# A change to a kernel

A Trainium2 kernel in Tile. Each change is traced through the code before it is run; then its result is given, and at the end why.

## The inputs

From the reference program:

~~~python
D_MODEL = 1024
BATCH = 1
SEQ = 256
DEPTH = 2
N_META = 16
BLOCK = 128
PAD = BLOCK - N_META
ROPE_THETA = 10000.0
NORM_EPS = 1e-6
MASK_VALUE = -1e30
MLA_HEADS = 8
MLA_Q_LORA = 256
MLA_KV_LORA = 128
MLA_NOPE = 64
MLA_ROPE = 32
MLA_V = 64
MLA_QK = MLA_NOPE + MLA_ROPE
SB_HEADS = 8
SB_HEAD_DIM = 64
DIFF_HEADS = 4
DIFF_HEAD_DIM = 64
DIFF_V_DIM = 2 * DIFF_HEAD_DIM
N_BRANCHES = 3
MLA_OUT = MLA_HEADS * MLA_V
SB_OUT = SB_HEADS * SB_HEAD_DIM
DIFF_QK = DIFF_HEADS * 2 * DIFF_HEAD_DIM
DIFF_OUT = DIFF_HEADS * DIFF_V_DIM
BRANCH_WIDTH = MLA_OUT + SB_OUT + DIFF_OUT
D_FF = 4 * D_MODEL
IN_SIZES = (MLA_Q_LORA, MLA_KV_LORA, MLA_ROPE,
            SB_OUT, SB_OUT, SB_OUT,
            DIFF_QK, DIFF_QK, DIFF_OUT,
            N_BRANCHES * D_MODEL)
IN_COLS = sum(IN_SIZES)
MOBA_HEAD_DIM = 128
MOBA_HEADS = D_MODEL // (2 * MOBA_HEAD_DIM)
MOBA_BLOCK = 256
MOBA_TOPK = 3
MOBA_QBLOCK = 32
GLA_DV = 128
GLA_HEADS = D_MODEL // (2 * GLA_DV)
GLA_DK = GLA_DV // 2
def setup_inputs(seed=0):
    out = dict(first_inputs(seed))
    for name, value in second_inputs(seed + 1).items():
        if name != "x":
            out[name + "_2"] = value
    return out
def setup_inputs(seed=0):
    import zlib
    import numpy as np
    out = dict(_drawn_inputs(seed))
    spreads = {}
    factors = {'mla_cq_norm_g': 8.0,
     'mla_ckv_norm_g': 6.136,
     'mla_q_norm_g': 8.0,
     'mla_k_norm_g': 7.693,
     'diff_q_norm_g': 3.447,
     'diff_k_norm_g': 3.57,
     'diff_out_norm_g': 3.11,
     'gate_b': 6.011,
     'rpe_bias_2': 10.772,
     'ev_gk_b_2': 8.0,
     'ev_norm_2': 27.923,
     'od_a_log_2': 3.989,
     'od_norm_2': 34.313}
    for name, (base, spread) in spreads.items():
        noise = np.random.default_rng([zlib.crc32(name.encode()), seed]).standard_normal(out[name].shape)
        drawn = base * np.exp(spread * noise) if base else spread * noise
        out[name] = __import__('jax').numpy.asarray(drawn.astype(out[name].dtype))
    for name, factor in factors.items():
        out[name] = (out[name] * factor).astype(out[name].dtype)
    return out
~~~

## The kernel

This version passes the check below. Parts that the changes do not touch are left out, as marked.

~~~python
import math
from contextlib import ExitStack
import numpy as np
import concourse.bass as bass
import concourse.tile as tile
from concourse import mybir
F32 = mybir.dt.float32
F32R = mybir.dt.float32r
BF16 = mybir.dt.bfloat16
I32 = mybir.dt.int32
AF = mybir.ActivationFunctionType
ALU = mybir.AluOpType
AX = mybir.AxisListType
PSUM = bass.MemoryType.PSUM
MUL, ADD, SUB, MAX = ALU.mult, ALU.add, ALU.subtract, ALU.max
LNEXP, EXPTANH, SILU = "natural_log_exp_and_others", "exp_and_others", "silu_and_others"
TABLED = (AF.Exp, AF.Ln, AF.Tanh, AF.Silu)
D = 1024
KD = 8
T = 272
S = 256
NM = 16
NEG = -1e30
EPS = 1e-6
ALPHA = float(4 ** 0.25)
NX = 28
# ... lines 27 to 36 left out
def constants():
    f = np.float32
    eye = np.eye(128, dtype=f)
# ... lines 40 to 60 left out
    for d, nm in ((32, "32"), (64, "64")):
        half = d // 2
        inv = np.exp(f(-math.log(10000.0)) * (f(2.0) * np.arange(half, dtype=f) / f(d))).astype(f)
        ang = (pos[:, None] * inv[None, :]).astype(f)
        cs, sn = np.cos(ang).T, np.sin(ang).T
        c["cos" + nm] = np.tile(np.concatenate([cs, cs], 0), (128 // d, 1)).astype(f)
        c["sin" + nm] = np.tile(np.concatenate([sn, sn], 0), (128 // d, 1)).astype(f)
    q, kk = np.meshgrid(np.arange(16), np.arange(16), indexing="ij")
    mm = np.where(kk <= q, f(0), f(NEG))
# ... lines 70 to 77 left out
    on = np.zeros((128, 240), f)
# ... lines 79 to 86 left out
    sq = np.zeros((128, 10, 8), f)
# ... lines 88 to 95 left out
def rpe_onehot():
# ... lines 97 to 101 left out
    oh = np.zeros((32, 384), f)
# ... lines 103 to 105 left out
def constants2():
    f = np.float32
    c = {}
    k, j = np.meshgrid(np.arange(128), np.arange(128), indexing="ij")
    c["ident"] = np.eye(128, dtype=f)
    c["ones"] = np.ones((128, 128), f)
    same = k // 64 == j // 64
    c["cum"] = np.where(same & (k <= j), f(1), f(0))
    c["bd64"] = np.where(same, f(1), f(0))
    sl = np.zeros((128, 31), f)
    sl[:, 15] = 1
    c["selrow"] = sl
    c["iota1"] = np.tile(np.arange(1, 129, dtype=f), (128, 1))
    for n in (1, 2, 4):
        c["iotap%d" % n] = (np.arange(128) % (128 // n) + 1).astype(f)[:, None]
    c["iota0"] = np.tile(np.arange(64, dtype=f), (128, 1))
    key = np.maximum(NF - np.arange(64), 0) * 1e6 - np.arange(64)
    c["keyr"] = np.tile(key.astype(f), (128, 1))
    c["keyc"] = np.concatenate([key, key]).astype(f)[:, None]
    c["iotax"] = np.tile(np.arange(NX, dtype=f), (128, 1))
    c["offx"] = np.tile(64 * (np.arange(NX, dtype=f) + 1), (128, 1))
    c["offxp"] = (64 * (np.arange(128) + 1)).astype(f)[:, None]
    ee = np.zeros((128, 2), f)
    ee[:, 0] = np.arange(128)
    ee[:, 1] = 1
    c["ecol"] = ee
    tri = np.where(np.arange(8)[None, :] < np.arange(8)[:, None], f(1), f(0)).reshape(1, 64)
    c["gtri"] = np.tile(tri, (128, 1))
    return c
def constants_even():
    f = np.float32
    k, j = np.meshgrid(np.arange(128), np.arange(128), indexing="ij")
    same = k // 64 == j // 64
    c = {}
    c["cum16"] = np.where(same & (k <= j), f(1 / 16), f(0))
    c["suf16"] = np.where(same & (k > j), f(1 / 16), f(0))
    c["anti"] = np.where(k + j == 127, f(1), f(0))
    m = np.zeros((128, 384), f)
    m[:32] = rpe_onehot()
    c["rpeoh"] = m
    m = np.zeros((128, 384), f)
    m[:, :127] = NEG
    c["rpemask"] = m
# ... lines 149 to 172 stand in the diff
    for n, a in d.items():
        off[n] = (o, a.shape[1])
        o += a.shape[1]
    return off, o
CONST = constants()
MASKS = {n: CONST.pop(n) for n in ("mcaus", "mstrT", "mmeta", "mmetaT")}
CONST_OFF, CONST_W = pack(CONST)
MASK_OFF, MASK_W = pack(MASKS)
CONST2, CONSTE, CONSTO, MASKS2 = constants2(), constants_even(), constants_odd(), masks2()
SMALL2 = [("ada_b", 96), ("lmg", 16), ("lmb", 16), ("lfg", 16), ("lfb", 16), ("gkb", 2), ("evn", 1),
          ("conv", 96), ("odn", 1), ("alog", 1), ("dtb", 1), ("rb", 128), ("rpe", 4), ("gkw", 256)]
def layout2(f, o):
    def t2(a):
        return np.concatenate([colvec(a[l]) for l in range(2)], 1)
    def rows(a, r0, n):
        m = np.zeros((128, a.shape[1]), np.float32)
        m[r0:r0 + n] = a
        return m
    d = {
# ... lines 192 to 194 left out
        "conv": f["od_conv_w_2"][0].reshape(4, 24, 128).transpose(2, 1, 0).reshape(128, 96),
        "odn": f["od_norm_2"][0][:, None],
        "alog": rows(f["od_a_log_2"][0][:, None], 32, 8), "dtb": rows(f["od_dt_bias_2"][0][:, None], 32, 8),
        "rb": np.tile(f["moe_router_b_2"].reshape(1, 128), (128, 1)),
        "rpe": rows(f["rpe_bias_2"], 0, 32), "gkw": rows(f["ev_gk_w2_2"][0], 0, 16),
    }
    o["small2"] = np.concatenate([d[n] for n, _ in SMALL2], 1)
# ... lines 202 to 205 left out
    o["ada_w"] = f["ada_w_2"].transpose(0, 2, 1).reshape(2, 24, 2, 128, 1024).transpose(0, 1, 3, 2, 4)
# ... lines 207 to 211 left out
    ba = np.zeros((1024, 128), np.float32)
# ... lines 213 to 225 left out
def prep(i):
# ... lines 227 to 234 left out
    pt = [w[:, :, offs[n]:offs[n + 1]] for n in range(10)]
    kr4 = np.concatenate([pt[2]] * 4, -1)
    pt[9] = pt[9].reshape(2, 1024, 3, 8, 128).transpose(0, 1, 3, 2, 4).reshape(2, 1024, 3072)
# ... lines 238 to 251 left out
    sm = []
    for l in range(2):
        qg, kg = f["mla_q_norm_g"][l], f["mla_k_norm_g"][l]
# ... lines 255 to 269 left out
SM_W = sum(n for _, n in SM_NAMES)
class Prog:
# ... lines 272 to 274 left out
    def mm(self, out, lhsT, rhs, start=True, stop=True, **k):
        self.nc.tensor.matmul(out, lhsT=lhsT, rhs=rhs, start=start, stop=stop, skip_group_check=True, **k)
    def act(self, out, src, func, **k):
        i = self.nc.scalar.activation(out, src, func, **k).ins
        if func in TABLED and not self.tc.in_control_flow:
            if self.cur_set:
                self.after(i, self.cur_set)
            self.in_set.append(i)
# ... lines 283 to 285 left out
    def act_set(self, name):
        p = self.nc.scalar.preload_act_table_set(name).ins
        for i in self.in_set or ([self.cur_set] if self.cur_set else []):
            self.after(p, i)
        self.cur_set, self.in_set = p, []
    def split(self, hi, lo, src):
        self.act(hi, src, AF.Copy)
        self.nc.vector.tensor_tensor(lo, src, hi.bitcast(F32), op=SUB)
    def wload(self, src, n):
# ... lines 295 to 297 left out
        hi = self.p_whl.tile([128, 1024], F32R, name="whi")
        lo = self.p_whl.tile([128, 1024], F32R, name="wlo")
        self.split(hi[:, :n], lo[:, :n], raw[:, :n])
        return hi, lo
    def lin(self, ps, w, xh, xl, nk, first=True, last=True):
        hi, lo = w
# ... lines 304 to 309 left out
    def rsq(self, out, ps, scale, newton=False, eps=EPS):
        nc = self.nc
        n = [ps.shape[0], ps.shape[1]]
        if not newton:
            self.act(out, ps, AF.Ln, scale=scale, bias=self.eps[:n[0]])
            self.act(out, out, AF.Exp, scale=-0.5)
            return
        v = self.p_tmp.tile([128, T], F32, name="rs_v", tag="t")[:n[0], :n[1]]
        if isinstance(eps, float):
            nc.vector.tensor_scalar(v, ps, scale, eps, op0=MUL, op1=ADD)
        else:
            nc.vector.scalar_tensor_tensor(v, ps, scale, eps, op0=MUL, op1=ADD)
        self.rsqrt(out, v)
# ... lines 323 to 326 left out
        self.act(y, y, AF.Exp, scale=-0.5)
# ... lines 328 to 369 left out
    def pools1(self, ctx):
        nc, ap = self.nc, self.ap
        P = lambda *a, **k: self.pool(ctx, *a, **k)
# ... lines 373 to 388 left out
        self.ps_mm = P("psmm", 2, space=PSUM)
        self.ps_s = P("pss", 1, space=PSUM)
# ... lines 391 to 393 left out
        sm = self.p_c.tile([128, 2 * SM_W], F32, name="sm")
        nc.scalar.dma_start(out=sm, in_=ap["small"])
        self.c = self.load_consts(self.p_c, "cst", CONST)
        self.sm = []
# ... lines 398 to 405 left out
        nc.vector.tensor_copy(self.identb, self.c["ident"])
        self.mb = self.load_masks(self.p_c, self.p_wraw, "masks", MASKS)
# ... lines 408 to 410 left out
        nc, one = self.nc, self.p_one
        hh = one.tile([128, KD, T], F32R, name="hh")
        hl = one.tile([128, KD, T], F32R, name="hl")
        ss = self.ps_s.tile([128, 512], F32, name="s")[:, :N]
# ... lines 415 to 419 left out
            sq = self.p_tmp3.tile([128, T], F32, name="sq")[:, :N]
# ... lines 421 to 431 left out
                nc.tensor.transpose(ps[:, c * 128:(c + 1) * 128], src[:, c, t * 128:(t + 1) * 128], self.c["ident"])
# ... lines 433 to 435 left out
        ps = self.ps_s.tile([128, 512], F32, name="s")
# ... lines 437 to 439 left out
            nc.tensor.transpose(ps[:n, c * 128:(c + 1) * 128], z[:, c, g * n:(g + 1) * n], self.c["ident"])
# ... lines 441 to 446 left out
        per = 128 // dv
# ... lines 448 to 451 left out
    def block1(self, l):
        nc, c, sm = self.nc, self.c, self.sm[l]
        ap = self.ap
        last = l == 1
        N = S if last else T
        one, tmp, tmp3 = self.p_one, self.p_tmp, self.p_tmp3
        hh, hl, ms = self.scaled(sm["ln1"], T)
        epv = one.tile([128, T], F32, name="epv")
        nc.vector.tensor_scalar(epv, ms, EPS, None, op0=MUL)
        rs = one.tile([128, T], F32, name="rs")
        self.rsqrt(rs, ms)
        ps = self.ps_s.tile([128, 512], F32, name="s")[:, :4]
# ... lines 464 to 470 left out
        def proj(what, j, n):
            w = self.wload(ap["w_in"][l, first[what] + j].rearrange("p k c -> p (k c)"), 1024)
            ps = self.ps_mm.tile([128, 512], F32, name="mm")[:, :n]
            self.lin(ps, w, lambda k: hh[:, k, :n], lambda k: hl[:, k, :n], KD)
            return ps
# ... lines 476 to 480 left out
                sq = tmp3.tile([128, T], F32, name="sq")[:, :n]
# ... lines 482 to 498 left out
        tiles = [(0, 128), (128, 128)] + ([] if last else [(256, 16)])
# ... lines 500 to 508 left out
                sq = tmp3.tile([128, T], F32, name="sq")
# ... lines 510 to 512 left out
                sq = tmp3.tile([128, T], F32, name="sq")[:, :N]
# ... lines 514 to 532 left out
                def spread(h, n):
                    ps = self.ps_s.tile([128, 512], F32, name="s")[:, :T]
                    w = 128 // n
                    for i in range(n):
                        self.mm(ps[w * i:w * i + w], c["ident"][q.row, q.row.start + h + i:q.row.start + h + i + 1].to_broadcast([8, w]), rk)
                    return ps
# ... lines 539 to 552 left out
        bank = self.ps_q.tile([128, 512], F32, name="k")
# ... lines 554 to 570 left out
        vA = one.tile([128, 4, T], F32, name="vT")
        wu = self.wload(ap["w_ukv"][l], 1024)
        for j in range(8):
            ps = self.ps_mm.tile([128, 512], F32, name="mm")[:, :T]
# ... lines 575 to 586 left out
            ps = self.ps_mm.tile([128, 512], F32, name="mm")[:, :N]
# ... lines 588 to 598 left out
        spread = sa.keys(96)
# ... lines 600 to 707 left out
                    s2 = tmp3.tile([128, T], F32, name="sq")[:, :N]
# ... lines 709 to 738 left out
                ps = self.ps_mm.tile([128, 512], F32, name="mm")[:, :N]
# ... lines 740 to 752 left out
        spread = sd.keys(64)
# ... lines 754 to 758 left out
        vC = one.tile([128, 4, T], F32, name="vT")
# ... lines 760 to 766 left out
        ps = self.ps_s.tile([128, 512], F32, name="s")[:, :2]
# ... lines 768 to 776 left out
        sq = self.p_qk.tile([128, 4, T], F32, name="sbq", tag="q")
        for j in range(4):
            nc.vector.scalar_tensor_tensor(sq[:, j, :N], proj("sbq", j, N), 0.125, rs[:, :N], op0=MUL, op1=MUL)
        vB = one.tile([128, 4, T], F32, name="vT")
# ... lines 781 to 846 left out
            ps = self.ps_mm.tile([128, 512], F32, name="mm")[:, :N]
            self.lin(ps, w, lambda k: mh[:, k, :N], lambda k: ml[:, k, :N], KD)
            nc.vector.tensor_tensor(self.xT[:, m, :N], self.xT[:, m, :N], ps, op=ADD)
        hh, hl, ms = self.scaled(sm["ln2"], N)
# ... lines 851 to 857 left out
                ps = self.ps_mm.tile([128, 512], F32, name="mm")[:, :N]
                self.lin(ps, w, lambda k: hh[:, k, :N], lambda k: hl[:, k, :N], KD)
                rl = tmp3.tile([128, T], F32, name="rl", tag="f")[:, :N]
# ... lines 861 to 866 left out
                ps = self.ps_mm.tile([128, 512], F32, name="mm")[:, :N]
# ... lines 868 to 872 left out
                f = tmp3.tile([128, T], F32, name="f2", tag="f")[:, :N]
# ... lines 874 to 888 left out
    def pools2(self, ctx, nw):
        P = lambda *a, **k: self.pool(ctx, *a, **k)
# ... lines 891 to 921 left out
    def layer_norm(self, t, g, b, bank, table=False):
        nc, ones = self.nc, self.c2["ones"]
        ps, ss = bank(), bank()
# ... lines 925 to 928 left out
            sq = self.p_tmp3.tile([128, T], F32, name="sq")[:, :S]
# ... lines 930 to 934 left out
        rs = self.p_tmp.tile([128, T], F32, name="lnr", tag="t")[:, :S]
# ... lines 936 to 944 left out
        hh = self.p_one.tile([128, KD, S], F32R, name="hh", tag="hh")
        hl = self.p_one.tile([128, KD, S], F32R, name="hl", tag="hl")
# ... lines 947 to 952 left out
        def proj(src):
            w = self.wload(src.rearrange("p k c -> p (k c)"), 1024)
            ps = self.ps_mm.tile([128, 512], F32, name="mm")[:, :S]
            self.lin(ps, w, lambda k: hh[:, k], lambda k: hl[:, k], KD)
            return ps
        return proj
    def mixer_out(self, l, w, oh, ol, tag="res"):
# ... lines 960 to 968 left out
            ps = self.ps_mm.tile([128, 512], F32, name="mm")[:, :S]
# ... lines 970 to 973 left out
    def gated_norm(self, o, w, gate, oh, ol):
        nc = self.nc
        sq = self.p_tmp3.tile([128, T], F32, name="sq")[:, :S]
        self.act(sq, o, AF.Square)
        ss = self.ps_s.tile([128, 512], F32, name="s")[:, :S]
        self.mm(ss, self.c2["ones"], sq)
        rs = self.p_tmp.tile([128, T], F32, name="gnr", tag="t")[:, :S]
        self.rsq(rs, ss, 1.0 / 128)
        of = self.p_tmp3.tile([128, T], F32, name="of", tag="f")[:, :S]
        nc.vector.scalar_tensor_tensor(of, o, w, rs, op0=MUL, op1=MUL)
        nc.vector.tensor_tensor(of, of, gate, op=MUL)
        self.split(oh, ol, of)
    def mixer_even(self, l):
        nc, ap, c, sm = self.nc, self.ap, self.c2, self.sm2
        with ExitStack() as ctx:
            self.pools2(ctx, 3)
            P = lambda *a, **k: self.pool(ctx, *a, **k)
# ... lines 991 to 993 left out
            one, tmp, tmp3 = self.p_one, self.p_tmp, self.p_tmp3
# ... lines 995 to 997 left out
            ident = c["ident"]
# ... lines 999 to 1009 left out
            proj = self.mixer_in(l)
            W = ap["ev_in"]
            silu = one.tile([128, 4, S], F32, name="silu")
# ... lines 1013 to 1016 left out
            qT = one.tile([128, 4, S], F32, name="qT")
            kT = one.tile([128, 4, S], F32, name="kT")
            vT = one.tile([128, 4, S], F32, name="vT")
# ... lines 1020 to 1027 left out
            def values(base):
                vT = one.tile([128, 4, S], F32, name="vT")
# ... lines 1030 to 1075 left out
            kend = one.tile([128, 2, S], F32, name="kend")
# ... lines 1077 to 1083 left out
            for t in range(2):
                ps = A()
                for h in range(4):
                    ts = slice(t * 128, (t + 1) * 128)
# ... lines 1088 to 1092 left out
            st = one.tile([128, 3, 4, 128], F32, name="st")
            nc.gpsimd.memset(st, 0.0)
            for i in range(3):
# ... lines 1096 to 1099 left out
                for h in range(4):
# ... lines 1101 to 1104 left out
                    else:
                        e = eb[p, h // 2, 64 * i + 63:64 * i + 64]
                        nc.vector.scalar_tensor_tensor(st[p, i, h], st[p, i - 1, h], e, kv[p, cs], op0=MUL, op1=ADD)
            oh = one.tile([128, KD, S], F32R, name="oh")
            ol = one.tile([128, KD, S], F32R, name="ol")
            for h in range(4):
# ... lines 1111 to 1113 left out
                for i in range(1, 4):
                    self.mm(o[:, 64 * i:64 * i + 64], st[:, i - 1, h], qe[:, h // 2, 64 * i:64 * i + 64], False, i == 3)
                self.gated_norm(o, sm["evn"], silu[:, h], oh[:, 4 + h], ol[:, 4 + h])
            for j in range(4):
                self.act(qT[:, j], proj(W[j]), AF.Copy, scale=128 ** -0.5)
            for j in range(4):
                nc.vector.tensor_copy(kT[:, j], proj(W[4 + j]))
            v = values(8)
            for h in range(4):
                Pt, rc = {}, {}
                for t in range(2):
                    n = 128 * (t + 1)
                    ps = A()[:, :n]
                    self.mm(ps, qT[:, h, t * 128:(t + 1) * 128], kT[:, h, :n], True, False)
# ... lines 1128 to 1130 left out
                    nc.vector.tensor_reduce(mx, ps, AX.X, MAX, negate=True)
                    e = p_P.tile([128, S], F32, name="e%d" % t)[:, :n]
                    s1 = tmp.tile([128, 1], F32, name="s1")
                    self.act(e, ps, AF.Exp, bias=mx, accum_out=s1)
                    nc.vector.reciprocal(s1, s1)
                    nc.vector.tensor_scalar(e, e, s1, None, op0=MUL)
                    Pt[t] = e
                ps = A()[:, :384]
                nc.tensor.transpose(ps[:, 0:128], Pt[0], ident)
                nc.tensor.transpose(ps[:, 128:256], Pt[1][:, 0:128], ident)
                nc.tensor.transpose(ps[:, 256:384], Pt[1][:, 128:256], ident)
                pt = p_P.tile([128, 384], F32, name="pt")
                self.act(pt, ps, AF.Copy)
                o = A()[:, :S]
                cs = slice(h * 128, (h + 1) * 128)
                self.mm(o, v[:, 0, cs], pt[:, 0:256], True, False)
                self.mm(o[:, 128:256], v[:, 1, cs], pt[:, 256:384], False, True)
                self.split(oh[:, h], ol[:, h], o)
# ... lines 1149 to 1154 stand in the diff
            self.ps_mm = P("psmm", 2, space=PSUM)
# ... lines 1156 to 1393 stand in the diff
        ident, m = c["ident"], self.modT[l]
        with ExitStack() as ctx:
            P = lambda *a, **k: self.pool(ctx, *a, **k)
            self.p_ew = P("ew", 12)
            p_r, one = P("rt", 1), P("mone", 1)
            p_x, p_d, p_h, p_y = P("xg", 2), P("dd", 2), P("hh", 2), P("yy", 2)
            ps_u, ps_b = P("psu", 2, space=PSUM), P("psb", 1, space=PSUM)
            ps_y, ps_c = P("psy", 2, space=PSUM), P("psc", 3, space=PSUM)
            A = lambda: ps_c.tile([128, 512], F32, name="o")
            bank = lambda: ps_y.tile([128, 512], F32, name="y")
            self.act_set(SILU)
            shared = self.eload([ap["sh"][l]])[0]
# ... lines 1406 to 1419 left out
            for t in range(2):
                for g in range(2):
                    ps = bank()
                    for j in range(4):
                        nc.tensor.transpose(ps[:, j * 128:(j + 1) * 128], h2[:, 4 * g + j, t * 128:(t + 1) * 128], ident)
                    cs = slice(g * 512, (g + 1) * 512)
                    self.split(hNh[:, t, cs], hNl[:, t, cs], ps)
# ... lines 1427 to 1464 left out
    def route(self, l, lg, p, A):
        nc, c, sm, mb = self.nc, self.c2, self.sm2, self.mb2
        v = nc.vector
        ident = c["ident"]
        R = {}
        til = lambda name, shape, dt=F32: p.tile(shape, dt, name=name)
        sc, sel = til("sc", [128, 2, 64]), til("sel", [128, 2, 64])
        f2 = lambda a: a.rearrange("p a b -> p (a b)")
        self.act(f2(sc), lg, AF.Tanh, scale=0.5)
        v.tensor_scalar(f2(sc), f2(sc), 0.5, 0.5, op0=MUL, op1=ADD)
# ... lines 1475 to 1479 left out
        gs, gm = til("gs", [128, 2, 8]), til("gm", [128, 2, 8])
        v.tensor_tensor(gs, m8[:, :, :, 0], m8[:, :, :, 1], op=ADD)
        gt, eq = til("gt", [128, 2, 8, 8]), til("eq", [128, 2, 8, 8])
        B = [128, 2, 8, 8]
# ... lines 1484 to 1488 left out
        v.tensor_scalar(gm, gm, 3.5, None, op0=ALU.is_lt)
# ... lines 1490 to 1498 left out
        M, W = til("M", [128, 2, 64]), til("W", [128, 2, 64])
        v.tensor_tensor(M, sel, rp, op=SUB)
        v.tensor_scalar(M, M, 2.5e30, None, op0=ALU.is_gt)
        v.tensor_tensor(W, sc, M, op=MUL)
# ... lines 1503 to 1510 left out
        ps = A()[:, :128]
# ... lines 1512 to 1515 left out
        v.scalar_tensor_tensor(f2(pp), ps, 1.0, f2(M), op0=ADD, op1=MUL)
        ps, pw = A()[:64, :S], A()[:64, :S]
        for t in range(2):
            ts = slice(t * 128, (t + 1) * 128)
# ... lines 1520 to 1525 left out
        ps = A()[:64, :2]
# ... lines 1527 to 1530 left out
        cnt, kc, kr = til("cnt", [64, 1]), til("kc", [64, 1]), til("kr", [64, 64])
# ... lines 1532 to 1535 left out
        v.scalar_tensor_tensor(kr, kr, kc, c["ones"][:64, :64], op0=ALU.is_gt, op1=MUL, accum_out=rank)
        v.tensor_scalar(Rm, c["iota0"][:64], rank, None, op0=ALU.is_equal)
        v.tensor_copy(Rb, Rm)
        ps = A()[:, :192]
# ... lines 1540 to 1555 left out
        ps = A()[:64, :2]
        self.mm(ps[:, 0:1], mb["ustr"][:64, :64], nb)
        st, en, Sx = til("st", [64, 1]), til("en", [64, 1]), til("Sx", [64, NX])
        v.tensor_copy(st, ps[:, 0:1])
        v.tensor_tensor(en, st, n, op=ADD)
        v.tensor_scalar(Sx, c["iotax"][:64], st, None, op0=ALU.is_ge)
        v.scalar_tensor_tensor(Sx, c["iotax"][:64], en, Sx, op0=ALU.is_lt, op1=MUL)
        v.scalar_tensor_tensor(st, st, 64.0, big, op0=MUL, op1=SUB)
        po = til("po", [64, S])
        v.tensor_scalar(po, ppT, st, None, op0=ADD)
        ps = A()[:, :2 * NX]
# ... lines 1567 to 1570 left out
        ps = A()
# ... lines 1572 to 1576 left out
        ps = A()[:1, :32]
# ... lines 1578 to 1585 left out
        ident = c["ident"]
# ... lines 1587 to 1625 left out
            C = p_h.tile([128, S], F32R, name="C")
# ... lines 1627 to 1669 left out
        two = [[(r, r + 1), (r + 2, r + 3)] for r in range(p, q, 4)]
# ... lines 1671 to 1746 left out
~~~

## The check

Each version is built for the chip and then run in the instruction-level simulator with its race detector on. The run must end, and the outputs must be finite and agree with the reference within bounds. A version can fail by a data race, a semaphore race, a deadlock, NaN or inf, wrong values, a read of memory that it has not written, or a refusal by the build. The simulator fills memory that was never written with NaN and refuses most reads of bytes that still belong to an earlier tile. Tile gives a tile its slot at its first write; tiles of one tag take their slots in the order in which the code first writes them, while other ready work may be reordered; a deadlock over slots is found when the kernel is built. The race detector takes semaphore waits and drains, with what follows from them, as order. Queue order serves between TensorE's matmuls and transposes, except in the row-tile case below; on another engine it does not order a compute instruction's write after an earlier compute instruction's read, whatever the distance. It also counts as data races, when nothing orders them, two engines on one PSUM bank and 32-partition quadrant, reads included; two matmuls from different row tiles of one tiling mode into one bank and quadrant; and two Pool instructions in which different Q7 cores both read or both write the same 16 partitions, the cores being counted from each operand's start partition. A wait on an engine's compute instruction covers its earlier compute instructions. Most reads of SBUF or PSUM bytes last written under another tensor's name are refused, padding included.

## Change 1, to the kernel above

~~~diff
--- before.py
+++ after.py
@@ -149,24 +149,23 @@
     return c
 def constants_odd():
     f = np.float32
-    k, j = np.meshgrid(np.arange(128), np.arange(128), indexing="ij")
+    k, j = np.meshgrid(np.arange(128) % 64, np.arange(64), indexing="ij")
     c = {}
-    lev = np.zeros((6, 128, 128), f)
     for n in range(6):
-        s = 1 << n
-        lev[n] = (k // (2 * s) == j // (2 * s)) & (k // s % 2 == 1) & (j // s % 2 == 0)
-    c["lev"] = lev.transpose(1, 0, 2).reshape(128, 768)
+        m = 1 << n
+        c["lev%d" % n] = ((k // (2 * m) == j // (2 * m)) & (k // m % 2 == 1) & (j // m % 2 == 0)).astype(f)
+    c["eye64"] = (k == j).astype(f)
     return c
 def masks2():
     f = np.float32
     k, j = np.meshgrid(np.arange(128), np.arange(128), indexing="ij")
-    same = k // 64 == j // 64
     c = {}
     c["ident"] = np.eye(128, dtype=f)
     c["ones"] = np.ones((128, 128), f)
     c["ustr"] = np.where(k < j, f(1), f(0))
-    c["mlow"] = np.where(same & (j < k), f(0), f(NEG))
-    c["mup"] = np.where(same & (j >= k), f(0), f(NEG))
+    k, j = np.meshgrid(np.arange(128) % 64, np.arange(64), indexing="ij")
+    c["mlow"] = np.where(j < k, f(0), f(NEG))
+    c["mup"] = np.where(j >= k, f(0), f(NEG))
     return c
 def pack(d):
     off, o = {}, 0
@@ -1149,6 +1148,7 @@
             self.mixer_out(l, ap["ev_out"], oh, ol)
     def mixer_odd(self, l):
         nc, ap, c, sm, mb = self.nc, self.ap, self.c2, self.sm2, self.mb2
+        v = nc.vector
         with ExitStack() as ctx:
             self.pools2(ctx, 3)
             P = lambda *a, **k: self.pool(ctx, *a, **k)
@@ -1156,238 +1156,250 @@
             self.ps_s = P("pss", 2, space=PSUM)
             self.ps_a = P("psa", 4, space=PSUM)
             one, tmp, tmp3 = self.p_one, self.p_tmp, self.p_tmp3
+            p_i = P("inv", 2)
             co = self.load_consts(one, "csto", CONSTO)
             A = lambda: self.ps_a.tile([128, 512], F32, name="a")
+            B = lambda: self.ps_s.tile([128, 512], F32, name="s")
+            til = lambda name, shape, dt=F32: one.tile(shape, dt, name=name)
             ident = c["ident"]
             W = ap["od_in"]
             proj = self.mixer_in(l)
-            bg = lambda name, tag=None: one.tile([128, KD, S], F32, name=name, tag=tag or name)
+            f2 = lambda a: a.rearrange("p a b -> p (a b)")
+            toks = lambda t: slice(t * 128, (t + 1) * 128)
             ps = proj(W[32])
-            br = one.tile([40, S], F32, name="br")
+            br, t1, lr, ea, gl = til("br", [40, S]), til("t1", [40, S]), til("lr", [40, S]), til("ea", [40, 1]), til("gl", [8, S])
             self.act(br[:8], ps[:8], AF.Copy)
             self.act(br[32:40], ps[32:40], AF.Identity, bias=sm["dtb"][32:40])
-            silu = bg("silu")
-            qT, kT, vT = bg("qT"), bg("kT"), bg("vT")
-            ss = self.ps_s.tile([128, 512], F32, name="s")[:16, :S]
-            def conv(j, dst):
-                ps = proj(W[j])
-                xp = tmp3.tile([128, 3 + S], F32, name="xp")
-                nc.vector.memset(xp[:, 0:3], 0.0)
-                self.act(xp[:, 3:3 + S], ps, AF.Copy)
-                a = tmp3.tile([128, T], F32, name="cv", tag="f")[:, :S]
-                w = sm["conv"][:, 4 * j:4 * j + 4]
-                nc.vector.tensor_scalar(a, xp[:, 0:S], w[:, 0:1], None, op0=MUL)
-                for i in range(1, 4):
-                    nc.vector.scalar_tensor_tensor(a, xp[:, i:i + S], w[:, i:i + 1], a, op0=MUL, op1=ADD)
-                self.act(dst, a, AF.Silu)
-            self.act_set(SILU)
-            for n, dst in ((0, qT), (1, kT)):
-                for h in range(8):
-                    conv(8 * n + h, dst[:, h])
-                    sq = tmp3.tile([128, T], F32, name="sq")[:, :S]
-                    self.act(sq, dst[:, h], AF.Square)
-                    r = 8 * n + h
-                    self.mm(ss, c["selrow"][:, 15 - r:31 - r], sq, r == 0, r == 15)
-            for h in range(8):
-                conv(16 + h, vT[:, h])
-            for h in range(8):
-                self.act(silu[:, h], proj(W[24 + h]), AF.Silu)
-            self.act_set(LNEXP)
-            t1 = one.tile([40, S], F32, name="t1")
-            lr = one.tile([40, S], F32, name="lr")
-            ea = one.tile([40, 1], F32, name="ea")
             for r in (slice(0, 8), slice(32, 40)):
                 self.act(t1[r], br[r], AF.Abs)
                 self.act(t1[r], t1[r], AF.Exp, scale=-1.0)
                 self.act(t1[r], t1[r], AF.Ln, bias=1.0)
-            nc.vector.scalar_tensor_tensor(lr[:8], br[:8], 0.0, t1[:8], op0=ALU.min, op1=SUB)
-            nc.vector.scalar_tensor_tensor(lr[32:40], br[32:40], 0.0, t1[32:40], op0=MAX, op1=ADD)
             self.act(ea[32:40], sm["alog"][32:40], AF.Exp)
-            nc.vector.tensor_scalar(ea[32:40], ea[32:40], -1.0, None, op0=MUL)
-            nc.vector.tensor_scalar(lr[32:40], lr[32:40], ea[32:40], None, op0=MUL)
-            gl = one.tile([8, S], F32, name="gl")
-            nc.vector.tensor_copy(gl, lr[32:40])
-            lb = one.tile([128, 2, 8], F32, name="lb")
-            gn = one.tile([128, 2, 8], F32, name="gn")
+            v.scalar_tensor_tensor(lr[:8], br[:8], 0.0, t1[:8], op0=ALU.min, op1=SUB)
+            v.scalar_tensor_tensor(lr[32:40], br[32:40], 0.0, t1[32:40], op0=MAX, op1=ADD)
+            v.tensor_scalar(ea[32:40], ea[32:40], -1.0, None, op0=MUL)
+            v.tensor_scalar(gl, lr[32:40], ea[32:40], None, op0=MUL)
+            self.act_set(SILU)
+            qT, kT = til("qT", [128, KD, S]), til("kT", [128, KD, S])
+            ss = B()[:16, :S]
+            def conv(j):
+                ps = proj(W[j])
+                xp = tmp3.tile([128, 3 + S], F32, name="xp")
+                v.memset(xp[:, 0:3], 0.0)
+                self.act(xp[:, 3:3 + S], ps, AF.Copy)
+                a = tmp3.tile([128, T], F32, name="cv", tag="f")[:, :S]
+                w = sm["conv"][:, 4 * j:4 * j + 4]
+                v.tensor_scalar(a, xp[:, 0:S], w[:, 0:1], None, op0=MUL)
+                for i in range(1, 4):
+                    v.scalar_tensor_tensor(a, xp[:, i:i + S], w[:, i:i + 1], a, op0=MUL, op1=ADD)
+                return a
+            for n, dst in ((1, kT), (0, qT)):
+                for h in range(8):
+                    r = 8 * n + h
+                    self.act(dst[:, h], conv(r), AF.Silu)
+                    sq = tmp3.tile([128, T], F32, name="sq")[:, :S]
+                    self.act(sq, dst[:, h], AF.Square)
+                    self.mm(ss, c["selrow"][:, 15 - r:31 - r], sq, r == 8, r == 7)
+            self.act_set(LNEXP)
+            lb, gn, gc, ek, beta, bge = (til(n, [128, 2, 8]) for n in ("lb", "gn", "gc", "ek", "beta", "bge"))
             ps = A()[:, :32]
             for t in range(2):
-                ts = slice(t * 128, (t + 1) * 128)
-                nc.tensor.transpose(ps[:, t * 8:t * 8 + 8], lr[:8, ts], ident[:8, :8])
-                nc.tensor.transpose(ps[:, 16 + t * 8:24 + t * 8], gl[:, ts], ident[:8, :8])
-            f2 = lambda a: a.rearrange("p a b -> p (a b)")
-            nc.vector.tensor_copy(f2(lb), ps[:, 0:16])
-            nc.vector.tensor_copy(f2(gn), ps[:, 16:32])
-            ps = A()[:, :32]
+                nc.tensor.transpose(ps[:, t * 8:t * 8 + 8], lr[:8, toks(t)], ident[:8, :8])
+                nc.tensor.transpose(ps[:, 16 + t * 8:24 + t * 8], gl[:, toks(t)], ident[:8, :8])
+            v.tensor_copy(f2(lb), ps[:, 0:16])
+            v.tensor_copy(f2(gn), ps[:, 16:32])
+            gm = til("gm", [128, 2, 2, 8])
+            for i in range(2):
+                v.tensor_scalar(gm[:, :, i], gn, c["bd64"][:, 64 * i:64 * i + 1], None, op0=MUL)
+            ps = A()[:, :64]
             for t in range(2):
                 self.mm(ps[:, t * 8:t * 8 + 8], c["cum"], gn[:, t])
                 self.mm(ps[:, 16 + t * 8:24 + t * 8], c["bd64"], gn[:, t])
-            gc = one.tile([128, 2, 8], F32, name="gc")
-            ngc = one.tile([128, 2, 8], F32, name="ngc")
-            gcb = one.tile([128, 2, 8], F32, name="gcb")
-            ek = one.tile([128, 2, 8], F32, name="ek")
-            beta = one.tile([128, 2, 8], F32, name="beta")
-            bge = one.tile([128, 2, 8], F32, name="bge")
-            nc.vector.tensor_copy(f2(gc), ps[:, 0:16])
-            nc.vector.tensor_scalar(f2(ngc), ps[:, 0:16], -1.0, None, op0=MUL)
-            nc.vector.tensor_tensor(f2(gcb), f2(gc), f2(lb), op=ADD)
-            nc.vector.tensor_tensor(f2(ek), ps[:, 16:32], f2(gc), op=SUB)
-            self.act(f2(ek), f2(ek), AF.Exp)
-            self.act(f2(beta), f2(lb), AF.Exp)
-            self.act(f2(bge), f2(gcb), AF.Exp)
+                self.mm(ps[:, 32 + t * 16:48 + t * 16], c["ones"], gm[:, t].rearrange("p a b -> p (a b)"))
+            dl = til("dl", [128, 4, 8])
+            self.act(f2(dl), ps[:, 32:64], AF.Exp)
+            v.tensor_copy(f2(gc), ps[:, 0:16])
+            v.tensor_tensor(f2(ek), ps[:, 16:32], f2(gc), op=SUB)
+            v.tensor_tensor(f2(bge), f2(gc), f2(lb), op=ADD)
+            for o, i in ((ek, ek), (beta, lb), (bge, bge)):
+                self.act(f2(o), f2(i), AF.Exp)
             ps = A()[:8, :S]
             for t in range(2):
-                self.mm(ps[:, t * 128:(t + 1) * 128], gn[:, t], c["cum"])
-            gcr = one.tile([8, S], F32, name="gcr")
-            ngcr = one.tile([8, S], F32, name="ngcr")
-            nc.vector.tensor_copy(gcr, ps)
-            nc.vector.tensor_scalar(ngcr, ps, -1.0, None, op0=MUL)
-            rq = one.tile([16, S], F32, name="rq")
+                self.mm(ps[:, toks(t)], gn[:, t], c["cum"])
+            gcr, ngcr = til("gcr", [8, S]), til("ngcr", [8, S])
+            v.tensor_copy(gcr, ps)
+            v.tensor_scalar(ngcr, ps, -1.0, None, op0=MUL)
+            identr = til("identr", [16, 16], F32R)
+            v.tensor_copy(identr, ident[:16, :16])
+            def spread(hi, lo, r):
+                ps = B()[:, :S]
+                n = hi.shape[0]
+                w = identr[:n, r:r + 1].to_broadcast([n, 128])
+                self.mm(ps, w, hi, True, False)
+                self.mm(ps, w, lo, False, True)
+                return ps
+            rq, rh, rl = til("rq", [16, S]), til("rh", [16, S], F32R), til("rl", [16, S], F32R)
             self.rsq(rq, ss, 1.0, newton=True)
-            qg = bg("qg")
-            dl = one.tile([128, 8, 4], F32, name="dl")
-            for n, dst in ((0, qT), (1, kT)):
+            self.act_set(EXPTANH)
+            self.split(rh, rl, rq)
+            for h in range(8):
+                v.tensor_tensor(kT[:, h], kT[:, h], spread(rh, rl, 8 + h), op=MUL)
+            for h in range(8):
+                v.scalar_tensor_tensor(qT[:, h], qT[:, h], 128 ** -0.5, spread(rh, rl, h), op0=MUL, op1=MUL)
+            hc = [(h, slice(64 * i, 64 * i + 64)) for h in range(8) for i in range(2)]
+            hs = lambda h: slice(h * 64, h * 64 + 64)
+            f3 = lambda a: a.rearrange("p (a b) -> p a b", a=8)
+            atT, X8 = til("atT", [128, 2, 8, 64]), til("X8", [128, 2, 8, 64])
+            eye = co["eye64"][:, None, :].to_broadcast([128, 8, 64])
+            def inverse(t):
+                a = p_i.tile([128, 8, 64], F32, name="ia")
+                d = p_i.tile([128, 8, 64], F32, name="id")
+                dps, ups = A(), A()
+                for o, x, y, m in ((dps, ngcr, gcr, "mlow"), (ups, gcr, ngcr, "mup")):
+                    for h, r in hc:
+                        oneh = ident[:8, h:h + 1].to_broadcast([8, 64])
+                        tk = slice(t * 128 + r.start, t * 128 + r.stop)
+                        self.mm(o[r, hs(h)], oneh, x[:, tk], h == 0, False)
+                        self.mm(o[r, hs(h)], y[:, tk], oneh, False, False)
+                    self.mm(f3(o), self.identb2, mb[m][:, None, :].to_broadcast([128, 8, 64]), False, True)
+                self.act(f2(a), dps, AF.Exp)
+                self.act(f2(d), ups, AF.Exp)
+                kk, qk = A(), A()
+                for o, x in ((kk, kT), (qk, qT)):
+                    for h, r in hc:
+                        tk = slice(t * 128 + r.start, t * 128 + r.stop)
+                        self.mm(o[r, hs(h)], kT[:, h, tk], x[:, h, tk])
                 for h in range(8):
-                    r = 8 * n + h
-                    ps = self.ps_s.tile([128, 512], F32, name="s")[:, :S]
-                    self.mm(ps, ident[:16, r:r + 1].to_broadcast([16, 128]), rq)
-                    if n == 0:
-                        nc.vector.scalar_tensor_tensor(dst[:, h], dst[:, h], 128 ** -0.5, ps, op0=MUL, op1=MUL)
-                    else:
-                        nc.vector.tensor_tensor(dst[:, h], dst[:, h], ps, op=MUL)
-            for h in range(8):
-                ps = self.ps_s.tile([128, 512], F32, name="s")[:, :S]
-                self.mm(ps, ident[:8, h:h + 1].to_broadcast([8, 128]), gcr)
-                e = tmp3.tile([128, T], F32, name="eg", tag="f")[:, :S]
-                self.act(e, ps, AF.Exp)
-                nc.vector.tensor_copy(dl[:, h], e.rearrange("p (i j) -> p i j", j=64)[:, :, 63])
-                nc.vector.tensor_tensor(qg[:, h], qT[:, h], e, op=MUL)
-            kbg = one.tile([128, 2, 8, 128], F32, name="kbg")
-            kend = one.tile([128, 2, 8, 128], F32, name="kend")
-            vb = one.tile([128, 2, 8, 128], F32, name="vb")
+                    v.scalar_tensor_tensor(a[:, h], kk[:, hs(h)], beta[:, t, h:h + 1], a[:, h], op0=MUL, op1=MUL)
+                v.tensor_tensor(atT[:, t], d, f3(qk), op=MUL)
+                X = X8[:, t]
+                Tm = p_i.tile([128, 8, 64], F32, name="iT")
+                yield
+                for lev in range(6):
+                    C = p_i.tile([128, 8, 64], F32, name="iC")
+                    eng = nc.gpsimd if lev else v
+                    eng.tensor_tensor(C, a, co["lev%d" % lev][:, None, :].to_broadcast([128, 8, 64]), op=MUL)
+                    ps = A()
+                    for h, r in hc:
+                        self.mm(ps[r, hs(h)], C[r, h], co["eye64"][r] if lev == 0 else X[r, h])
+                    if lev == 0:
+                        v.scalar_tensor_tensor(X, f3(ps), -1.0, eye, op0=MUL, op1=ADD)
+                        v.scalar_tensor_tensor(Tm, C, -1.0, eye, op0=MUL, op1=ADD)
+                        yield
+                        continue
+                    Y = p_i.tile([128, 8, 64], F32, name="iY")
+                    self.act(f2(Y), ps, AF.Copy)
+                    ps = A()
+                    for h, r in hc:
+                        self.mm(ps[r, hs(h)], Tm[r, h], Y[r, h])
+                    if lev < 5:
+                        pt = A()
+                        for h, r in hc:
+                            self.mm(pt[r, hs(h)], Y[r, h], Tm[r, h])
+                    v.scalar_tensor_tensor(X, f3(ps), -1.0, X, op0=MUL, op1=ADD)
+                    if lev < 5:
+                        v.scalar_tensor_tensor(Tm, f3(pt), -1.0, Tm, op0=MUL, op1=ADD)
+                    yield
+            both = [inverse(t) for t in range(2)]
+            for _ in range(7):
+                for g in both:
+                    next(g)
+            vT, silu = til("vT", [128, KD, S]), til("silu", [128, KD, S])
+            for h in range(16):
+                th = tmp3.tile([128, T], F32, name="th", tag="sq")[:, :S]
+                a = conv(16 + h) if h < 8 else proj(W[16 + h])
+                self.act(th, a, AF.Tanh, scale=0.5)
+                v.scalar_tensor_tensor((vT if h < 8 else silu)[:, h % 8], th, 1.0, a, op0=ADD, op1=MUL)
+                if h == 7:
+                    kbg, kend, vb = (til(n, [128, 2, 8, 128]) for n in ("kbg", "kend", "vb"))
+                    v.tensor_scalar(f2(beta), f2(beta), 0.5, None, op0=MUL)
+                    for t in range(2):
+                        for g in range(2):
+                            gs = slice(4 * g, 4 * g + 4)
+                            sc = lambda x: x[:, t, gs, None].to_broadcast([128, 4, 128])
+                            ps = B()
+                            for j in range(4):
+                                nc.tensor.transpose(ps[:, j * 128:(j + 1) * 128], kT[:, 4 * g + j, toks(t)], ident)
+                            p4 = ps.rearrange("p (a b) -> p a b", a=4)
+                            v.tensor_tensor(kbg[:, t, gs], p4, sc(bge), op=MUL)
+                            for j in range(4):
+                                self.act(kend[:, t, 4 * g + j], p4[:, j], AF.Copy, scale=ek[:, t, 4 * g + j:4 * g + j + 1])
+                            ps = B()
+                            for j in range(4):
+                                nc.tensor.transpose(ps[:, j * 128:(j + 1) * 128], vT[:, 4 * g + j, toks(t)], ident)
+                            v.tensor_tensor(vb[:, t, gs], ps.rearrange("p (a b) -> p a b", a=4), sc(beta), op=MUL)
+                    self.split(rh[:8], rl[:8], gcr)
+                    qg = til("qg", [128, KD, S])
+                    for i in range(8):
+                        e = tmp3.tile([128, T], F32, name="eg", tag="f")[:, :S]
+                        self.act(e, spread(rh[:8], rl[:8], i), AF.Exp)
+                        nc.gpsimd.tensor_tensor(qg[:, i], qT[:, i], e, op=MUL)
+            wv = one.tile([128, 2, 8, 128], F32, name="wv", tag="vT")
+            kc = til("kc", [128, KD, S])
             for t in range(2):
-                ts = slice(t * 128, (t + 1) * 128)
                 for g in range(2):
-                    ps = A()
-                    pv = A()
-                    for j in range(4):
-                        nc.tensor.transpose(ps[:, j * 128:(j + 1) * 128], kT[:, 4 * g + j, ts], ident)
-                        nc.tensor.transpose(pv[:, j * 128:(j + 1) * 128], vT[:, 4 * g + j, ts], ident)
+                    ps, pc = A(), A()
                     for j in range(4):
                         h = 4 * g + j
-                        cs = slice(j * 128, (j + 1) * 128)
-                        nc.vector.tensor_scalar(kbg[:, t, h], ps[:, cs], bge[:, t, h:h + 1], None, op0=MUL)
-                        self.act(kend[:, t, h], ps[:, cs], AF.Copy, scale=ek[:, t, h:h + 1])
-                        self.act(vb[:, t, h], pv[:, cs], AF.Copy, scale=beta[:, t, h:h + 1])
-            atT = one.tile([128, 2, 8, 128], F32, name="atT", tag="hh")
-            X8 = one.tile([128, 2, 8, 128], F32, name="X8", tag="hl")
-            wv = one.tile([128, 2, 8, 128], F32, name="wv", tag="vT")
-            kc = bg("kc")
-            fl3 = lambda a: a.rearrange("p a b -> p (a b)")
-            p_i = P("inv", 2)
-            for t in range(2):
-                ts = slice(t * 128, (t + 1) * 128)
+                        for i in range(2):
+                            r = slice(64 * i, 64 * i + 64)
+                            self.mm(ps[r, j * 128:(j + 1) * 128], X8[r, t, h], vb[r, t, h])
+                            self.mm(pc[:, j * 128 + 64 * i:j * 128 + 64 * i + 64], kbg[r, t, h], X8[r, t, h])
+                    v.tensor_copy(wv[:, t, 4 * g:4 * g + 4].rearrange("p a b -> p (a b)"), ps)
+                    self.act(kc[:, 4 * g:4 * g + 4, toks(t)], pc.rearrange("p (a b) -> p a b", a=4), AF.Copy)
+            self.act_set(LNEXP)
+            oT = one.tile([128, KD, S], F32, name="oT", tag="kT")
+            oh = one.tile([128, KD, S], F32R, name="oh", tag="hh")
+            ol = one.tile([128, KD, S], F32R, name="ol", tag="hl")
+            st, vn = til("st", [128, 8, 128]), til("vn", [128, 8, 128])
+            hodn = til("hodn", [128, 1])
+            v.tensor_scalar(hodn, sm["odn"], 0.5, None, op0=MUL)
+            def norm(t):
                 for g in range(2):
-                    hs = range(4 * g, 4 * g + 4)
-                    a = p_i.tile([128, 4, 128], F32, name="ia")
-                    dps, ups = A(), A()
-                    for j, h in enumerate(hs):
-                        cs = slice(j * 128, (j + 1) * 128)
-                        oneh = ident[:8, h:h + 1].to_broadcast([8, 128])
-                        self.mm(dps[:, cs], oneh, ngcr[:, ts], j == 0, False)
-                        self.mm(dps[:, cs], self.identb2, mb["mlow"], False, True)
-                        self.mm(ups[:, cs], oneh, gcr[:, ts], j == 0, False)
-                        self.mm(ups[:, cs], self.identb2, mb["mup"], False, True)
-                    d = p_i.tile([128, 4, 128], F32, name="id")
-                    for j, h in enumerate(hs):
-                        cs = slice(j * 128, (j + 1) * 128)
-                        self.act(a[:, j], dps[:, cs], AF.Exp, bias=gcb[:, t, h:h + 1])
-                        self.act(d[:, j], ups[:, cs], AF.Exp, bias=ngc[:, t, h:h + 1])
-                    kk, qk = A(), A()
-                    for j, h in enumerate(hs):
-                        cs = slice(j * 128, (j + 1) * 128)
-                        self.mm(kk[:, cs], kT[:, h, ts], kT[:, h, ts])
-                        self.mm(qk[:, cs], kT[:, h, ts], qT[:, h, ts])
-                    nc.vector.tensor_tensor(fl3(a), fl3(a), kk, op=MUL)
-                    nc.vector.tensor_tensor(atT[:, t, 4 * g:4 * g + 4], d, qk.rearrange("p (a b) -> p a b", a=4), op=MUL)
-                    X = X8[:, t, 4 * g:4 * g + 4]
-                    Tm = p_i.tile([128, 4, 128], F32, name="iT")
-                    idb = ident[:, None, :].to_broadcast([128, 4, 128])
-                    for lev in range(6):
-                        C = p_i.tile([128, 4, 128], F32, name="iC")
-                        lm = co["lev"][:, lev * 128:(lev + 1) * 128][:, None, :].to_broadcast([128, 4, 128])
-                        nc.gpsimd.tensor_tensor(C, a, lm, op=MUL)
-                        ps = A()
-                        p3 = ps.rearrange("p (a b) -> p a b", a=4)
-                        for j in range(4):
-                            self.mm(p3[:, j], C[:, j], ident if lev == 0 else X[:, j])
-                        if lev == 0:
-                            nc.vector.scalar_tensor_tensor(X, p3, -1.0, idb, op0=MUL, op1=ADD)
-                            nc.vector.scalar_tensor_tensor(Tm, C, -1.0, idb, op0=MUL, op1=ADD)
-                            continue
-                        Y = p_i.tile([128, 4, 128], F32, name="iY")
-                        self.act(Y, p3, AF.Copy)
-                        ps = A()
-                        p3 = ps.rearrange("p (a b) -> p a b", a=4)
-                        for j in range(4):
-                            self.mm(p3[:, j], Tm[:, j], Y[:, j])
-                        if lev < 5:
-                            ps = A()
-                            p4 = ps.rearrange("p (a b) -> p a b", a=4)
-                            for j in range(4):
-                                self.mm(p4[:, j], Y[:, j], Tm[:, j])
-                        nc.vector.scalar_tensor_tensor(X, p3, -1.0, X, op0=MUL, op1=ADD)
-                        if lev < 5:
-                            nc.vector.scalar_tensor_tensor(Tm, p4, -1.0, Tm, op0=MUL, op1=ADD)
+                    gs = slice(4 * g, 4 * g + 4)
+                    o = oT[:, gs, toks(t)]
+                    sq = p_i.tile([128, 4, 128], F32, name="gsq", tag="iC")
+                    self.act(sq, o, AF.Square)
                     ps = A()
-                    for j, h in enumerate(hs):
-                        self.mm(ps[:, j * 128:(j + 1) * 128], X[:, j], vb[:, t, h])
-                    nc.vector.tensor_copy(wv[:, t, 4 * g:4 * g + 4].rearrange("p a b -> p (a b)"), ps)
-                    ps = A()
-                    for j, h in enumerate(hs):
-                        self.mm(ps[:, j * 128:(j + 1) * 128], kbg[:, t, h], X[:, j])
-                    self.act(kc[:, 4 * g:4 * g + 4, ts], ps.rearrange("p (a b) -> p a b", a=4), AF.Copy)
-            oT = bg("oT", "kT")
-            st = one.tile([128, 8, 128], F32, name="st")
-            vn = [one.tile([128, 8, 128], F32, name="vn%d" % i) for i in range(2)]
-            for i in range(2):
-                nc.gpsimd.memset(vn[i][64 - 64 * i:128 - 64 * i], 0.0)
+                    self.mm(ps, c["ones"], f2(sq))
+                    rs = p_i.tile([128, 4, 128], F32, name="grs", tag="iY")
+                    self.rsq(f2(rs), ps, 1.0 / 128)
+                    of = p_i.tile([128, 4, 128], F32, name="gof", tag="ia")
+                    v.scalar_tensor_tensor(of, o, hodn, rs, op0=MUL, op1=MUL)
+                    v.tensor_tensor(of, of, silu[:, gs, toks(t)], op=MUL)
+                    self.split(oh[:, gs, toks(t)], ol[:, gs, toks(t)], of)
             for i in range(4):
                 t, r = i // 2, slice(64 * (i % 2), 64 * (i % 2) + 64)
                 is_ = slice(64 * i, 64 * i + 64)
-                V = vn[i % 2]
+                V = vn[r] if i else wv[r, 0]
                 for g in range(2):
                     gs = slice(4 * g, 4 * g + 4)
-                    if i == 0:
-                        nc.vector.tensor_copy(V[r, gs], wv[r, t, gs])
-                    else:
+                    if i:
                         ps = A()
                         for j in range(4):
                             self.mm(ps[r, j * 128:(j + 1) * 128], kc[:, 4 * g + j, is_], st[:, 4 * g + j])
-                        nc.vector.tensor_tensor(V[r, gs], wv[r, t, gs], ps[r].rearrange("p (a b) -> p a b", a=4), op=SUB)
-                    po = self.ps_mm.tile([128, 512], F32, name="mm")[:, :256]
+                        v.tensor_tensor(vn[r, gs], wv[r, t, gs], ps[r].rearrange("p (a b) -> p a b", a=4), op=SUB)
+                    if i < 3:
+                        pk = A()
+                        for j in range(4):
+                            self.mm(pk[:, j * 128:(j + 1) * 128], kend[r, t, 4 * g + j], V[:, 4 * g + j])
+                    po = B()[:, :256]
                     for j in range(4):
                         h = 4 * g + j
                         cs = slice(j * 64, (j + 1) * 64)
                         if i:
                             self.mm(po[:, cs], st[:, h], qg[:, h, is_], j == 0, False)
-                        self.mm(po[:, cs], V[:, h], atT[:, t, h, is_.start % 128:is_.start % 128 + 64], j == 0 and i == 0, True)
+                        self.mm(po[:, cs], V[:, h], atT[r, t, h], j == 0 and i == 0, True)
                     self.act(oT[:, gs, is_], po.rearrange("p (a b) -> p a b", a=4), AF.Copy)
-                    if i == 3:
-                        continue
-                    ps = A()
-                    for j in range(4):
-                        self.mm(ps[:, j * 128:(j + 1) * 128], kend[:, t, 4 * g + j], V[:, 4 * g + j])
                     if i == 0:
-                        nc.vector.tensor_copy(st[:, gs].rearrange("p a b -> p (a b)"), ps)
-                    else:
+                        v.tensor_copy(st[:, gs].rearrange("p a b -> p (a b)"), pk)
+                    elif i < 3:
                         for j in range(4):
                             h = 4 * g + j
-                            nc.vector.scalar_tensor_tensor(st[:, h], st[:, h], dl[:, h, i:i + 1], ps[:, j * 128:(j + 1) * 128],
-                                                           op0=MUL, op1=ADD)
-            oh = one.tile([128, KD, S], F32R, name="oh", tag="qT")
-            ol = one.tile([128, KD, S], F32R, name="ol", tag="vb")
-            for h in range(8):
-                self.gated_norm(oT[:, h], sm["odn"], silu[:, h], oh[:, h], ol[:, h])
+                            v.scalar_tensor_tensor(st[:, h], st[:, h], dl[:, i, h:h + 1], pk[:, j * 128:(j + 1) * 128],
+                                                   op0=MUL, op1=ADD)
+                if i >= 2:
+                    norm(i - 2)
             self.mixer_out(l, ap["od_out"], oh, ol, "kbg")
     def moe(self, l):
         nc, ap, c, sm = self.nc, self.ap, self.c2, self.sm2
~~~

### Trace

1. Hunks.
- `constants_odd`: `lev` becomes `lev0`..`lev5` and `eye64`, each [128, 64], row index mod 64.
- `masks2`: `mlow`, `mup` shrink to [128, 64].
- `mixer_odd`: `p_i` opened earlier; helpers `A` (psa, 4 banks), `B` (pss, 2 banks); gates computed before `act_set(SILU)`; `ss` filled k first; new `gm`, `dl` [128,4,8], `identr`, `rh`, `rl` (F32R), `spread`; `inverse(t)` as two interleaved generators on [128,8,64] with matmuls on partition halves `r`; Tanh form of silu; `wv`/`kc` loop with K=64 operands; single `vn`; `norm(t)` on tags iC, iY, ia; tags kT, hh, hl, vT reused.

2. Gates. `v.tensor_scalar(gl, lr[32:40], ea[32:40], ...)`: both inputs start at 32, output at 0, all rows written before. `lr[32:40]` is left unscaled, but only `lr[:8]` and `gl` are transposed. The table set active for these early Exp/Ln calls is fixed in lines left out.

3. `ss`. The order of r is 8..15, then 0..7; start at `r == 8` is the first matmul, stop at `r == 7` the last. Each writes 16 partitions × 256 columns, so the group is whole. `ss` holds one pss slot until `rsqrt` input `tensor_scalar` reads it; the first `spread` follows `rq`, so no slot cycle forms.

4. `gm`, `dl`. `bd64[:, 0]` is 1 on partitions 0-63 and `bd64[:, 64]` on 64-127. Column 32 + 16t + 8i + h is the sum of g over chunk 2t+i, which is `dl[:, 2t+i, h]`, the index used in `dl[:, i, h:h + 1]`. The six matmuls each start and none accumulates, so cleared bits leave data intact.

5. `spread`. `identr`, `rh`, `rl` are written by engine ops under their own F32R names; hi starts and lo adds. The rewrite `split(rh[:8], rl[:8], gcr)` comes after 16 TensorE reads, and Tile makes it wait on them across engines.

6. `dps`/`ups` written-bits. h=0, r=0:64: start clears the bank on quadrants 0-1, columns 0:64 are written, the second matmul adds. h=0, r=64:128: start clears quadrants 2-3 only. h=1..7: no start, bits clear, first overwrites, second adds. The closing mask matmul covers 128×512 with all bits set and adds. The value in `dps` is -gc[col] + gc[row] + mask, and beta enters later as the scalar of `scalar_tensor_tensor`, matching the old bias `gcb`. Is the K=128 mask matmul a different row tile from the K=8 ones? It is another tiling mode, and the K=8 operands all start at partition 0, so the rule does not apply.

7. `kk`, `qk`: K=128 rows, outputs on `o[r, hs(h)]`, single matmuls with start. Both halves are filled for all 8 heads, so `f3(qk)` reads 512 written columns.

8. Level loop. `self.mm(ps[r, hs(h)], C[r, h], ...)` uses row tile 0 for r=0:64, writing quadrants 0-1, and row tile 64 for r=64:128, writing quadrants 2-3. The two row tiles share a bank and never a quadrant, which the check's bank-and-quadrant rule allows. The same holds for `Tm[r, h], Y[r, h]` and `pt`. Slots: ia, id, iT have 2 slots for t=0 and t=1; iC and iY rotate each level and are released by their matmuls. Per level `ps`, `ps`, `pt` are 3 of 4 psa banks. The generator has 1 + 6 = 7 yields, equal to `range(7)`. The Pool multiply has all operands from partition 0, one core per 16 partitions.

9. Tanh block. `(th + 1) * a` is 2·silu(a). `beta` is halved at h == 7, after `inverse` read it, for `vb`; `hodn` halves the gate. `bge` came from `lb` and is untouched. For h ≥ 8 `a` is PSUM, read by ScalarE and then by VectorE, which waits on `th`; one PSUM input only. `p4` is read by VectorE (`kbg`) and ScalarE (`kend`) in one bank; Tile serializes two engines on one bank within a tile, so that pair is ordered.

10. The `wv`/`kc` loop, t=0, g=0. `ps` output `ps[r, j * 128:(j + 1) * 128]` follows `r`: row tile 0 to quadrants 0-1, row tile 64 to quadrants 2-3, disjoint. Now `self.mm(pc[:, j * 128 + 64 * i:j * 128 + 64 * i + 64], kbg[r, t, h], X8[r, t, h])`:
- j=0, i=0: lhsT `kbg[0:64, 0, 0]` is K=64, M=128, row tile at partition 0; output `pc[:, 0:64]`, partitions 0-127.
- j=0, i=1: lhsT `kbg[64:128, 0, 0]`, row tile at partition 64; output `pc[:, 64:128]`, partitions 0-127.
- j=3, i=1: `pc[:, 448:512]`, row tile 64, after `pc[:, 384:448]` from row tile 0.
Both have the same shape, so one tiling mode; `pc` is one [128, 512] fp32 tile, one bank, and both write all four quadrants. Does anything order them? Between them stands only the `ps` matmul of i=1, whose inputs `X8`, `vb` are the same tiles already waited for at i=0 and whose bank `ps` was taken at i=0. No semaphore wait on the i=0 `pc` matmul arises, since Tile gives two TensorE instructions queue order only, and the check says queue order does not serve across row tiles. The Trainium skill, page "PSUM — Partial Sum Buffer", states that different row tiles may not access one bank at the same time, that software must synchronize them, and that disjoint columns do not help. The old code used K=128 `kbg[:, t, h]` against a block-diagonal X and had no such pair. This is a PSUM conflict, on every schedule.

11. Recurrence. i=0: `V = wv[0:64, 0]`, `pk` and `po` all from row tile 0. i=1: `V = vn[64:128]`; `pk` all from row tile 64; `po` mixes K=128 `st` matmuls with K=64 row tile 64, different modes. `vn[r, gs]` is written before it is read for the same `gs`, so the dropped memsets are not missed. A `pk`/`po` bank reused from i to i+1 is handed over through its reader's release. `po` is read from old `st` before the update, which waits on TensorE.

12. Tags. `oT` on kT follows the last kT transpose. `oh`/`ol` on hh/hl are first written in `norm(0)` at i=2, after the last `proj` in program order, with no dependency back. `wv` follows the vT transposes. `norm(0)` reads tokens 0-127 (i=0,1), `norm(1)` tokens 128-255 (i=2,3), both written. SBUF: `oh`, `ol` no longer alias qT/vb, `atT`/`X8` take 4 KiB each of their own, one `vn` of 4 KiB goes; the total depends on pools left out and cannot be formed.

13. Weighing. Steps 2-9, 11 and 12 show no certain fault; a build refusal for space or for an F32R broadcast weight cannot be derived from printed lines. Step 10 is certain: `pc[:, 0:64]` from row tile 0 and `pc[:, 64:128]` from row tile 64 write the same bank and quadrants with only queue order between them. The forecast is that the race detector stops the run there with a data race.

Verdict before the run: it fails with a data race (chance of passing: 6 in 100).

### Result

The version failed with a data race.

~~~text
PsumBankConflict: PSUM bank conflict (core 0): PE WRITE(a_22940) and the earlier PE WRITE(a_22940) both use PSUM bank 7, partitions 0-31, and nothing orders them: the earlier instruction is PE instruction #11916 and engine PE is only synchronized with PE instructions through #11866. PSUM collision: two Tensor Engine matmuls from different row tiles (stationary operands at SBUF partitions 0 and 64, tiling mode 64x128) write the same PSUM bank quadrant (partitions 0-127 and 0-127) without ordering. The PE array runs different row tiles of one tiling mode concurrently; on trn2 this is NRT error 1004 (PSUM_COLLISION) at 4 or more fp32 columns per matmul and silently wrong sums at 1-2 columns.
Prior Instruction I-22942 :  PE Matmult out=[dt.float32@a_22940_set:[[512, 128], [1, 64]]] in=[dt.float32@X8_21399_set:[[1024, 64], [1, 64]], dt.float32@kbg_22546_set:[[2048, 64], [1, 128]]] start_tensor_calc=True stop_tensor_calc=True tile_size=(64, 128) tile_position=(0, 0) 
Current Instruction I-22944 :  PE Matmult out=[dt.float32@a_22940_set+64:[[512, 128], [1, 64]]] in=[dt.float32@X8_21399_set+65536:[[1024, 64], [1, 64]], dt.float32@kbg_22546_set+131072:[[2048, 64], [1, 128]]] start_tensor_calc=True stop_tensor_calc=True tile_size=(64, 128) tile_position=(64, 0) 
~~~

## Trying a fix

Step 10 found this fault: I-22942 and I-22944 are its `pc` matmuls at j=0, from stationary partitions 0 and 64, both in bank 7 across partitions 0-127. A repair must give each row tile its own PSUM bank; the `ps` halves already use disjoint quadrants.

~~~diff
--- before.py
+++ after.py
@@ -1339,5 +1339,5 @@
             for t in range(2):
                 for g in range(2):
-                    ps, pc = A(), A()
+                    ps, pc = A(), (A(), A())
                     for j in range(4):
                         h = 4 * g + j
@@ -1345,7 +1345,8 @@
                             r = slice(64 * i, 64 * i + 64)
                             self.mm(ps[r, j * 128:(j + 1) * 128], X8[r, t, h], vb[r, t, h])
-                            self.mm(pc[:, j * 128 + 64 * i:j * 128 + 64 * i + 64], kbg[r, t, h], X8[r, t, h])
+                            self.mm(pc[i][:, j * 64:j * 64 + 64], kbg[r, t, h], X8[r, t, h])
                     v.tensor_copy(wv[:, t, 4 * g:4 * g + 4].rearrange("p a b -> p (a b)"), ps)
-                    self.act(kc[:, 4 * g:4 * g + 4, toks(t)], pc.rearrange("p (a b) -> p a b", a=4), AF.Copy)
+                    for i in range(2):
+                        self.act(kc[:, 4 * g:4 * g + 4, t * 128 + 64 * i:t * 128 + 64 * i + 64], pc[i][:, :256].rearrange("p (a b) -> p a b", a=4), AF.Copy)
             self.act_set(LNEXP)
             oT = one.tile([128, KD, S], F32, name="oT", tag="kT")
~~~

Each `pc[i]` receives only row tile 64·i, so the two row tiles never share a bank and quadrant. Three of four `psa` banks are live per group, and reuse waits on the evacuating reader. Two copies fill every token of `kc`, reading only the 256 written columns. The recurrence, `norm` and `mixer_out` have not yet run and may hide a second fault or wrong values, but the printed recurrence uses one K=64 row tile per chunk. Chance of passing: 82 in 100.

The patched version passed the check.

The pass confirms that giving each row tile its own `pc` tile ends the reported overlap, and shows no second fault in this check; the patched version was not run on a chip. The patch cures the fault and keeps the K=64 split. It takes a third `psa` bank and one more ScalarE copy per group. "A repair must give each row tile its own PSUM bank" is too strong: a wait between the two matmuls would also order them.

## Why change 1 failed

The rule that decides comes from the check, and agrees with the Trainium skill, page "PSUM — Partial Sum Buffer": matmuls from different row tiles of one tiling mode must not write one bank and quadrant unsynchronized. The earlier kernel used a K=128 `kbg[:, t, h]`, a single row tile, so these writes needed no more than queue order.

Whether a chip would meet this fault too was not run: that page reports error 1004 at 4 or more fp32 columns per matmul, and these write 64, but a `ps` matmul of another tiling mode stands between them.

The trace in hindsight. Step 10 decided it. Step 8 was loose on two counts on which nothing turned: at level 0 VectorE also reads `C`, for `Tm`, so matmuls alone do not release that slot, and only levels 1 to 4 take three `psa` banks, level 0 taking one and level 5 two. Step 2 rested on left-out lines for the table set, and step 12 could not form the SBUF total. The failing version was built and ran, which settles the doubts over space and the F32R broadcast weight. The patched version differs only in the `wv`/`kc` loop, so it keeps the shared banks on disjoint quadrants of step 8 and the mixed modes of steps 6 and 11, which the check accepts.

To carry over. When a K=128 matmul is split into K=64 halves at SBUF partitions 0 and 64, list the bank and output partitions of each half. Halves of one tiling mode whose outputs share a quadrant of one bank conflict unless something orders them, such as a wait or an explicit drain between them; giving them separate PSUM tiles also cures it, while disjoint columns and queue order do not separate row tiles.
